# A change to a kernel

A Trainium2 kernel in Tile. Each change is traced through the code before it is run; then its result is given, and at the end why.

## The inputs

From the reference program:

~~~python
D_MODEL = 1024
BATCH = 1
SEQ = 512
DEPTH = 1
MEM_LEN = 256
HEAD_DIM = 64
NSA_HEADS = 8
NSA_KV_HEADS = 2
NSA_GROUP = NSA_HEADS // NSA_KV_HEADS
SB_HEADS = 8
MIX_WIDTH = (NSA_HEADS + SB_HEADS) * HEAD_DIM
CMP_LEN = 32
CMP_STRIDE = 16
CMP_HIDDEN = 256
SEL_BLOCK = 64
SEL_TOPK = 16
WINDOW = 512
Q_BLOCK = 128
ROT_DIM = HEAD_DIM // 4
ROPE_THETA = 500000.0
MEM_HEADS = 4
D_FF = 2816
NORM_EPS = 1e-6
NEG = -1e30
FORCE_SCORE = 1e4
KV_W = NSA_KV_HEADS * HEAD_DIM
IN_SPLITS = [NSA_HEADS * HEAD_DIM, KV_W, KV_W, KV_W, KV_W, KV_W, KV_W, NSA_HEADS * 3,
             SB_HEADS * HEAD_DIM, SB_HEADS * HEAD_DIM, SB_HEADS * HEAD_DIM]
IN_COLS = sum(IN_SPLITS)
kernel_name = "hymba_nsa_stickbreak_macaron_memory"
~~~

The reference program's inputs, by name, type and shape:

~~~text
x: float32 [1, 512, 1024]
mem: float32 [1, 256, 1024]
positions: int32 [1, 512]
ffn1_norm: float32 [1, 1024]
ffn1_wg: float32 [1, 1024, 2816]
ffn1_wu: float32 [1, 1024, 2816]
ffn1_wd: float32 [1, 2816, 1024]
mix_norm: float32 [1, 1024]
w_in: float32 [1, 1024, 2840]
nsa_q_norm: float32 [1, 64]
nsa_kc_norm: float32 [1, 64]
nsa_ks_norm: float32 [1, 64]
nsa_kw_norm: float32 [1, 64]
cmp_pos_k: float32 [1, 32, 64]
cmp_w1_k: float32 [1, 2048, 256]
cmp_w2_k: float32 [1, 256, 64]
cmp_pos_v: float32 [1, 32, 64]
cmp_w1_v: float32 [1, 2048, 256]
cmp_w2_v: float32 [1, 256, 64]
w_out: float32 [1, 1024, 1024]
mem_x_norm: float32 [1, 1024]
mem_kv_norm: float32 [1, 1024]
mem_wq: float32 [1, 1024, 256]
mem_wk: float32 [1, 1024, 256]
mem_wv: float32 [1, 1024, 256]
mem_q_norm: float32 [1, 64]
mem_k_norm: float32 [1, 64]
mem_wo: float32 [1, 256, 1024]
ffn2_norm: float32 [1, 1024]
ffn2_wg: float32 [1, 1024, 2816]
ffn2_wu: float32 [1, 1024, 2816]
ffn2_wd: float32 [1, 2816, 1024]
~~~

## The kernel

This version passes the check below. Parts that the changes do not touch are left out, as marked.

~~~python
import numpy as np
from contextlib import ExitStack
import concourse.bass as bass
import concourse.tile as tile
from concourse import mybir
F32 = mybir.dt.float32
F32R = mybir.dt.float32r
I32 = mybir.dt.int32
AF = mybir.ActivationFunctionType
OP = mybir.AluOpType
AX = mybir.AxisListType
P = 128
T = 512
D = 1024
ND = D // P
DFF = 2816
NF = DFF // P
MEM = 256
HD = 64
# ... lines 20 to 29 left out
BANKS = {"mm": 2, "at": 5, "sm": 1}
NRAW, NW = 4, 15
KEPT = {"wn": 0, "mq": 0, "mo": 0}
# ... lines 33 to 37 left out
C_ID, C_ONE, C_BD, C_ROT = (i * P for i in range(4))
C_CMA = 4 * P
C_CMK = C_CMA + NT * 32
C_FRQ = C_CMK + NT * 32
N_CONST = C_FRQ + 1
R_ID, R_TRI, R_NONE, R_SBM, R_NSM = (i * P for i in range(5))
G_F1, G_MIX, G_MX, G_MKV, G_F2, G_Q, G_KC, G_KS, G_KW, G_MQ, G_MK = 0, 8, 16, 24, 32, 40, 41, 42, 43, 44, 45
# ... lines 45 to 51 stand in the diff
UNITS = [("1g", NF), ("1u", NF), ("1d", ND * len(GROUPS)), ("vs", 4), ("sq", 4), ("sk", 4), ("ks", 1), ("kw", 1), ("vg", 4),
         ("kc", 1), ("vc", 1), ("qn", 4), ("ws", 4), ("mk", 2), ("mv", 2), ("wn", 4), ("mq", 2), ("mo", 2),
         ("2g", NF), ("2u", NF), ("2d", ND * len(GROUPS))]
UNIT_AT = {n: sum(k for _, k in UNITS[:i]) for i, (n, _) in enumerate(UNITS)}
MIDDLE = """sb_proj.1 sb_values nsa_values sb_proj.0 sb_head.0.1 rope sb_head.0.0 nsa_key.1 nsa_key.0 sb_head.1.0 sb_proj.2
sb_head.2.0 sb_head.2.1 sb_proj.3 sb_head.3.0 cmp_mlp.0 cmp_mlp.1 cmp_keys mem_norm sb_head.3.1 cmp_values nsa_query.1
nsa_query.2 nsa_query.3 nsa_query.0 nsa_scores.0.1 nsa_compressed.0 nsa_out.0.1 sb_head.1.1 wout_sb nsa_scores.1.0
nsa_compressed.1 nsa_scores.1.1 nsa_out.1.1 mem_keys nsa_scores.0.0 mem_values nsa_out.0.0 nsa_out.1.0 wout_nsa.0
mem_query.0.0 mem_head.0.0.1 mem_query.0.1 mem_head.0.0.0 nsa_compressed.2 mem_head.0.1.1 mem_head.0.1.0 mem_out.0
right.0.0 nsa_scores.2.1 right.0.1 nsa_scores.2.0 right.0.3 right.0.2 nsa_compressed.3 gate.12 nsa_out.2.1 gate.10
nsa_scores.3.0 nsa_scores.3.1 gate.14 nsa_out.2.0 nsa_out.3.1 nsa_out.3.0 gate.13 gate.1 wout_nsa.1 mem_query.1.1
mem_query.1.0 mem_head.1.0.1 gate.16 gate.11 mem_head.1.0.0 mem_head.1.1.1 mem_head.1.1.0 gate.20 mem_out.1 gate.9
right.1.2 gate.17 gate.19 right.1.0 right.1.1 gate.8 right.1.3 gate.15 gate.6 gate.21 gate.18"""
FREQS = np.float32(500000.0) ** (-np.arange(0, 16, 2, dtype=np.float32) / np.float32(16))
def _constants():
    c = np.zeros((P, N_CONST), np.float32)
    r = np.arange(P)
    c[:, C_ID:C_ID + P] = np.eye(P)
# ... lines 70 to 91 left out
    __slots__ = ("idx", "eng", "call", "calls", "ns", "deps", "users", "tiles", "new", "table", "port", "nbytes", "columns", "prio", "part", "missing",
                 "ready", "start", "end")
class Planner:
# ... lines 95 to 107 left out
    def __init__(self, tc):
# ... lines 109 to 111 left out
        self.ops = []
        self.slots = {}
# ... lines 114 to 118 left out
        self.first = {}
        self.bias = 0
        self.part = 0
        self.after = None
    def tile(self, t, tag, bufs, psum=False, keep=0):
        n = t.tensor.name
        self.slots[n] = tag
        self.limit[tag] = bufs
        self.keep[tag] = keep
        if psum:
            self.psum.add(n)
        return t
    def box(self, ap):
# ... lines 132 to 137 left out
        width = 1 + sum(abs(s) * (k - 1) for s, k in dims[1:])
        return n, p0, p0 + dims[0][1], c0, c0 + width
    def cost(self, eng, method, out, ins, args, kw):
        n = 1
        for s in out.shape[1:]:
            n *= s
# ... lines 144 to 151 stand in the diff
        if eng == "vector":
            if method == "reciprocal":
                return 65 + 6.3 * n
            if method == "tensor_reduce":
# ... lines 156 to 159 left out
            fast = method in ("tensor_copy", "tensor_scalar", "memset") and not src_psum
            return 65 + (0.52 if fast else 1.04) * n
        if eng == "gpsimd":
            return 60 + (2.3 if method == "tensor_tensor" else 1.16) * n
        return 50
    def shares(self, eng, method, ins):
        if eng == "gpsimd":
            return method != "memset"
# ... lines 168 to 170 left out
        return wide >= (1 if method in ("tensor_copy", "tensor_scalar") else 2)
    def on(self, kind, method, *args):
        calls = []
        for e in ENGINES[kind].split():
            a = args
            if method == "scale":
                out, src, factor = args
                a = (out, src, factor, 1.0, OP.mult, OP.mult)
            if method == "abs":
                out, src = args
                if e == "scalar":
# ... lines 182 to 187 stand in the diff
                calls.append((e, "activation", (out, src, AF.Copy), {}))
            else:
                calls.append((e, "activation", (out, src, AF.Copy), {"scale": factor}))
        self.add_any(calls)
    def add(self, eng, method, args, kw):
        self.add_any([(eng, method, args, kw)])
    def add_any(self, calls):
        op = Op()
        op.idx = len(self.ops)
        op.part = self.part
        op.prio = op.idx + self.bias
        op.calls = {}
        op.port = {}
        for eng, method, args, kw in calls:
            out = args[0]
            ins = [a for a in args[1:] if hasattr(a, "tensor")]
            ins += [a for k, a in kw.items() if k != "accum_out" and hasattr(a, "tensor")]
            op.calls[eng] = (method, args, kw, self.cost(eng, method, out, ins, args, kw))
            op.port[eng] = self.shares(eng, method, ins)
        eng, method, args, kw = calls[0]
        out = args[0]
        ins = [a for a in args[1:] if hasattr(a, "tensor")]
        ins += [a for k, a in kw.items() if k != "accum_out" and hasattr(a, "tensor")]
# ... lines 211 to 223 left out
        op.deps, op.users, op.tiles, op.new = set() if self.after is None else {self.after}, [], [], []
        for aps, write in ((ins, False), (outs, True)):
            for ap in aps:
                n, p0, p1, c0, c1 = self.box(ap)
                acc = self.access.setdefault(n, [])
                keep = []
                for a in acc:
                    i, w, q0, q1, d0, d1 = a
                    over = q0 < p1 and p0 < q1 and d0 < c1 and c0 < d1
                    if over and (write or w) and i != op.idx:
                        op.deps.add(i)
                    if not (write and p0 <= q0 and q1 <= p1 and c0 <= d0 and d1 <= c1):
                        keep.append(a)
                keep.append((op.idx, write, p0, p1, c0, c1))
                self.access[n] = keep
                if n in self.slots and n not in op.tiles:
                    op.tiles.append(n)
                    self.uses[n] = self.uses.get(n, 0) + 1
                    if n not in self.first:
                        self.first[n] = op.idx
                        op.new.append(n)
        self.ops.append(op)
    def order(self):
        for op in self.ops:
            for d in op.deps:
                self.ops[d].users.append(op.idx)
        hold = {}
        for _ in range(TRIES):
            out = self.attempt(hold)
            if out is not None:
                return out
        raise RuntimeError("the plan is stuck")
# ... lines 256 to 271 stand in the diff
        busy = {e: 0.0 for e in engines}
        events = []
        def push(op):
            for e in op.calls:
                heapq.heappush(heaps[e], (op.prio, op.idx))
        for op in ops:
            if op.missing == 0:
                push(op)
        table, dma_free, now, out = "e", 0.0, 0.0, []
# ... lines 281 to 304 stand in the diff
            return True
        while len(out) < len(ops):
            for e in engines:
                while busy[e] <= now:
                    skipped, got = [], None
                    while heaps[e]:
                        item = heapq.heappop(heaps[e])
                        if started[item[1]]:
                            continue
                        if fits(ops[item[1]]) and (not ops[item[1]].port[e] or port.get(e, 0) <= now):
                            got = ops[item[1]]
                            break
                        skipped.append(item)
                        if len(skipped) > SKIP:
                            break
                    for item in skipped:
                        heapq.heappush(heaps[e], item)
                    if got is None:
# ... lines 323 to 330 stand in the diff
                    if op.table is not None and op.table != table:
                        table = op.table
                        ns += self.TABLE_NS
                    if e == "tensor":
                        tick = int(now / self.TICK_NS)
                        if columns.get(tick - 1, 0) < self.TICK_COLUMNS:
                            ns *= 2
                        columns[tick] = columns.get(tick, 0) + op.columns
# ... lines 339 to 345 left out
                    heapq.heappush(events, (op.end, 0, op.idx))
                    if op.end != busy[e]:
                        heapq.heappush(events, (busy[e], 2, op.idx))
                    out.append(op)
# ... lines 350 to 363 stand in the diff
                if kind == 0:
                    op = ops[i]
                    for n in op.tiles:
                        left[n] -= 1
                        if left[n] == 0:
                            heapq.heappush(events, (now + self.FREE_NS, 3, self.slots[n]))
                    for u in op.users:
                        v = ops[u]
# ... lines 372 to 382 left out
                elif kind == 1:
                    push(ops[i])
                elif kind == 3:
                    free[i] += 1
                if events and events[0][0] <= now:
                    _, kind, i = heapq.heappop(events)
# ... lines 389 to 400 left out
    def emit(self, op):
        method, args, kw = op.call
        return getattr(getattr(self.nc, op.eng), method)(*args, **kw)
class Kernel:
    def __init__(self, ctx, tc, xT, memT, pos, gains, const, conste, ws, wraw, pe, w2, out):
# ... lines 406 to 411 left out
        self.cp = ep(tc.tile_pool(name="const", bufs=1))
        self.wp = ep(tc.tile_pool(name="weights", bufs=3))
        self.sp = ep(tc.tile_pool(name="big", bufs=NBIG))
        self.mp = ep(tc.tile_pool(name="small", bufs=4))
# ... lines 416 to 421 left out
    def t2(self, dt=F32, shape=(P, T)):
        t = self.sp.tile(list(shape), dt, tag="t2", name=self.name("t"))
        return self.nc.tile(t, "t2", NBIG, keep=KEEP)
    def ps(self, tag="mm", shape=(P, T)):
        bufs = BANKS[tag]
        t = self.pp.tile(list(shape), F32, tag=tag, name=self.name("p"), bufs=bufs)
        return self.nc.tile(t, tag, bufs, psum=True)
    def small(self, shape, tag="s", bufs=4):
        t = self.mp.tile(list(shape), F32, tag=tag, name=self.name("s"), bufs=bufs)
        return self.nc.tile(t, tag, bufs)
    def wtile(self, tag, dt, bufs, shape=(P, T)):
        t = self.wp.tile(list(shape), dt, tag=tag, name=self.name(tag), bufs=bufs)
        return self.nc.tile(t, tag, bufs, keep=None)
# ... lines 435 to 437 left out
        raw = self.wtile("raw", F32, NRAW, (P, 1024))
# ... lines 439 to 442 left out
    def wsplit(self, src, tile=None):
        nc = self.nc
        w = src.shape[-1]
        hi, lo = [self.wtile("w", F32R, NW)[:, :w] if tile is None else tile(F32R)[:, :w] for _ in range(2)]
# ... lines 447 to 452 left out
        raw = self.load(name, i)
# ... lines 454 to 462 left out
        raw = self.wtile("raw", F32, NRAW, (P, 1024))
        self.nc.sync.dma_start(raw, self.wraw[i])
        return raw
    def mm3(self, out, w, x, first, last):
        nc = self.nc
        nc.tensor.matmul(out, w[0], x[0], start=first, stop=False, skip_group_check=True)
        nc.tensor.matmul(out, w[0], x[1], start=False, stop=False, skip_group_check=True)
        nc.tensor.matmul(out, w[1], x[0], start=False, stop=last, skip_group_check=True)
    def split(self, src, hi, lo, kind="copy"):
# ... lines 472 to 477 stand in the diff
        y, t = self.t2()[:pn, :w], self.t2()[:pn, :w]
        nc.scalar.activation(t, ps, AF.Ln, bias=self.eps[:pn], scale=1.0 / n)
        nc.scalar.activation(y, t, AF.Exp, scale=-0.5)
        nc.scalar.activation(t, y, AF.Square, scale=n ** -0.5)
        nc.vector.scalar_tensor_tensor(t, ps, n * EPS, t, OP.add, OP.mult)
        nc.vector.scalar_tensor_tensor(out, t, -3.0, y, OP.add, OP.mult)
    def setup(self):
# ... lines 485 to 488 left out
        self.one = self.cp.tile([P, 1], F32, name="one")
# ... lines 490 to 495 left out
        ps = self.ps("sm")[:, :P]
        for _ in range(NWARM):
            nc.tensor.matmul(ps, zero, zero, start=True, stop=True)
        nc.sync.dma_start(self.g, self.gains_d)
        self.x = [self.t2() for _ in range(ND)]
        raw = self.ahead["1g", 0] = self.wtile("raw", F32, NRAW, (P, 1024))
# ... lines 502 to 504 left out
        for d in range(1, ND):
            nc.sync.dma_start(self.x[d], self.xT[d])
            if d == 4:
                raw = self.ahead["1u", 0] = self.wtile("raw", F32, NRAW, (P, 1024))
# ... lines 509 to 515 stand in the diff
        nc.vector.tensor_scalar(self.gh[:, G_MQ - G_Q:G_MQ - G_Q + 1], self.g[:, G_MQ:G_MQ + 1], -0.5 * HD ** -0.5,
                                None, OP.mult)
        nc.vector.tensor_scalar(self.gm, self.g[:, :G_Q], -0.5, None, OP.mult)
        e = self.wtile("raw", F32, NRAW, (P, 1024))
        nc.sync.dma_start(e[:, :5 * P], self.conste_d)
        nc.scalar.activation(self.cr, e[:, :5 * P], AF.Copy)
    def norm_block(self, src, gcol, hi, lo, acc, first):
        nc = self.nc
        g = self.g[:, gcol:gcol + 1]
        nc.scalar.activation(hi, src, AF.Copy, scale=g)
        nc.vector.scalar_tensor_tensor(lo, src, g, hi.bitcast(F32), OP.mult, OP.subtract)
        self.square(src, acc, first)
    def square(self, src, acc, first):
        nc = self.nc
        if first:
            nc.scalar.activation(acc, src, AF.Square)
        else:
            sq = self.t2()[:, :src.shape[-1]]
            nc.scalar.activation(sq, src, AF.Square)
            nc.on("norm", "tensor_tensor", acc, acc, sq, OP.add)
    def norm_rstd(self, acc, out):
        w = acc.shape[-1]
        ps = self.ps("sm")[:, :w]
        self.nc.tensor.matmul(ps, self.c[:, C_ONE:C_ONE + P], acc, start=True, stop=True)
        self.rstd(ps, D, out)
    def norm_x(self, gcol):
        hs = []
        acc = self.t2()
# ... lines 544 to 550 left out
    def proj(self, ps, u, hs, first=True, last=True):
# ... lines 552 to 572 left out
        pu = self.ps("at")
# ... lines 574 to 609 left out
        for src, n0, n1 in ((t12, "t1", "t2"), (t34, "t3", "t4")):
# ... lines 611 to 614 left out
    def prod(self, ps, w, B, b, first=True):
# ... lines 616 to 621 left out
        raw = self.load(k + "g", f)
# ... lines 623 to 629 left out
    def wino_up(self, k, f, B, a, gt=None):
# ... lines 631 to 640 left out
        early = gt is not None
        X, Y, Z = self.ps("mm")[:, :H], self.ps("at"), self.ps("at")[:, :H]
        u2, u3 = [self.wtile("half", F32, NHALF, (P, H)) for _ in range(2)]
# ... lines 644 to 674 left out
        raw = self.load(k + "d", c * ND + j, n * P)
        u = [self.wsplit(raw[:, i * P:min(i + 4, n) * P]) for i in range(0, n, 4)]
        ps = self.ps("mm" if j % 2 else "at")
# ... lines 678 to 680 left out
        for part in FEED.split():
# ... lines 682 to 688 left out
    def pair(self):
        return self.t2(F32R), self.t2(F32R)
    def rope_tables(self):
# ... lines 692 to 721 left out
        nc.scalar.activation(k, a, AF.Sin, scale=0.5)
        nc.vector.tensor_tensor(k, k, k, OP.mult)
        nc.vector.tensor_scalar(self.C, k, -2.0, 1.0, OP.mult, OP.add)
    def head_norm(self, src, gcol, dst, rope=None):
        nc = self.nc
        w = src.shape[-1]
        sq = self.t2()[:, :w]
        nc.scalar.activation(sq, src, AF.Square)
        ps = self.ps("sm")[:, :w]
        nc.tensor.matmul(ps, self.c[:, C_BD:C_BD + P], sq, start=True, stop=True)
        r = self.t2()[:, :w]
        self.rstd(ps, HD, r)
        g = self.gh[:, gcol - G_Q:gcol - G_Q + 1]
        if rope is None:
            nc.vector.scalar_tensor_tensor(dst, src, g, r, OP.mult, OP.mult)
            return
        nc.vector.scalar_tensor_tensor(src, src, g, r, OP.mult, OP.mult)
        t = self.t2()[:, :w]
        nc.on("rope", "tensor_tensor", t, src, rope[1], OP.mult)
        pr = self.ps("sm")[:, :w]
        nc.tensor.matmul(pr, self.c[:, C_ROT:C_ROT + P], t, start=True, stop=True)
        nc.on("rope", "tensor_tensor", src, src, rope[0], OP.mult)
        nc.vector.tensor_tensor(dst, pr, src, OP.add)
    def rcol(self, r, n):
# ... lines 746 to 753 stand in the diff
    def v_evac(self, ps, col, dst):
        nc = self.nc
        src = ps.rearrange("p (h d) -> p h d", d=HD)
        nc.scalar.activation(dst[:, :, 0, :], src, AF.Copy, scale=col)
        nc.vector.scalar_tensor_tensor(dst[:, :, 1, :], src, col, dst[:, :, 0, :].bitcast(F32), OP.mult, OP.subtract)
    def sb_values(self, hs, col):
        V = []
        for t, ps in self.token_proj(hs, "vs", T, ["at"] * 4):
            v = []
            for i in range(2):
                v.append(self.t2(F32R).rearrange("p (h a d) -> p h a d", a=2, d=HD))
                self.v_evac(ps[:, i * 256:(i + 1) * 256], col[:, t:t + 1], v[i])
            V.append(v)
        return V
    def sb_proj(self, hs, r, b):
        nc = self.nc
        qk = []
        for which in range(2):
            u = self.unit(("sq", "sk")[which], b)
            ps = self.ps()
            self.proj(ps, u, hs)
            t = self.t2()
            if which == 0:
# ... lines 777 to 785 stand in the diff
        cr = self.cr
        banks = [self.ps("at") for _ in range(3)]
        place = [(0, 0), (1, 0), (2, 0), (1, 384)]
        used = [T, T, 256]
        def reg(kt, q0):
            b, c = place[kt]
# ... lines 792 to 798 stand in the diff
        sh, sl = [], []
        for b in range(3):
            w = used[b]
            t = self.t2()[:, :w]
            nc.on("abs", "abs", t, banks[b][:, :w])
            nc.scalar.activation(t, t, AF.Exp, scale=-1.0)
            nc.scalar.activation(t, t, AF.Ln, bias=1.0)
            nc.vector.scalar_tensor_tensor(t, banks[b][:, :w], 0.0, t, OP.max, OP.add)
            hi, lo = self.t2(F32R)[:, :w], self.t2(F32R)[:, :w]
            self.split(t, hi, lo, "pool copy")
            sh.append(hi)
            sl.append(lo)
        for kt in reversed(range(NT)):
            for k2 in reversed(range(kt, NT)):
                b, c = place[k2]
                w = cr[:, R_TRI:R_TRI + P] if k2 == kt else cr[:, R_NONE:R_NONE + P]
                for s in (sh, sl):
                    nc.tensor.matmul(reg(kt, k2), w, s[b][:, c:c + (NT - k2) * P], start=False,
                                     stop=(k2 == kt and s is sl), skip_group_check=True)
# ... lines 818 to 824 left out
        acc = self.ps("at")
        for kt in range(NT):
# ... lines 827 to 833 left out
    def cmp_mlp(self, ps, r, ui, pei):
        nc = self.nc
        A = self.wtile("raw", F32, NRAW, (P, 2, T))
        nc.sync.dma_start(A[:, :, T - 16:], self.pe_d[pei])
        for g in range(2):
            gp = slice(g * HD, (g + 1) * HD)
            nc.vector.scalar_tensor_tensor(A[:HD, g, :T - 16], ps[gp, :T - 16], -0.5, r[gp, :T - 16], OP.mult, OP.mult)
            nc.vector.scalar_tensor_tensor(A[HD:, g, :T - 16], ps[gp, 16:], -0.5, r[gp, 16:], OP.mult, OP.mult)
        po = [self.ps("at") for _ in range(2)]
# ... lines 843 to 849 left out
        hid = []
        for m in range(2):
# ... lines 852 to 863 left out
            nc.vector.tensor_scalar(t, t, 1.0, None, OP.add)
            nc.vector.reciprocal(t, t)
            nc.vector.tensor_tensor(h, h, t, OP.mult)
            hid.append(h)
        return hid
    def cmp_keys(self, hid):
        nc = self.nc
        nc.after = len(nc.ops) - 1
        ps = self.ps("sm")
        for m in range(2):
            nc.tensor.matmul(ps[:, :64], self.w2[:, m, :P], hid[m].rearrange("p g n -> p (g n)"),
# ... lines 875 to 881 left out
        for g in range(2):
            nc.vector.tensor_copy(rc[:, g * 32:g * 32 + 31], self.C[:, 31::16])
            nc.vector.tensor_copy(rs[:, g * 32:g * 32 + 31], self.S[:, 31::16])
# ... lines 885 to 903 stand in the diff
                nc.tensor.matmul(ps[:32, :HD], hid[m][:, g], self.w2[:, m, P:], start=(m == 0), stop=(m == 1))
            v = self.t2(F32R)
# ... lines 906 to 925 stand in the diff
        nc.scalar.activation(t[:, :256], t[:, :256], AF.Exp)
        nc.on("compressed", "tensor_tensor", tv, tv, mk[:, None, :].to_broadcast([P, 8, 32]), OP.mult)
        sm = self.small([P, 8], tag="sm")
        nc.vector.tensor_reduce(sm, tv, AX.X, OP.add)
        nc.vector.tensor_scalar(sm, sm, 1e-30, None, OP.max)
        nc.vector.reciprocal(sm, sm)
        gv = gates[:, qt].rearrange("p (g b r) -> p b g r", g=2, b=4)
# ... lines 933 to 950 stand in the diff
                nc.vector.tensor_reduce(nm, s[:, :w], AX.X, OP.max, negate=True)
                i = br * 4 + b
                at = i * w % (T // w * w)
                if at == 0:
                    t = self.t2()
                p = t[:, at:at + w]
                nc.scalar.activation(p, s[:, :w], AF.Exp, bias=nm, accum_out=sums[:, i:i + 1])
                ps_all.append(p)
# ... lines 959 to 963 left out
        for i in range(8):
            nc.on("softmax", "scale", ps_all[i], ps_all[i], sums[:, i:i + 1])
        return ps_all
    def nsa_out(self, qt, g, tv, ps_all, V, vc, o):
# ... lines 968 to 980 stand in the diff
                for b in range(4):
                    nc.tensor.transpose(pt[:, b * P:(b + 1) * P], ps_all[br * 4 + b][:, kt * P:(kt + 1) * P],
                                        self.c[:, C_ID:C_ID + P])
                hi, lo = self.t2(F32R), self.t2(F32R)
                self.evac_split(pt, hi, lo)
                v = V[kt][:, br * 2 + g].rearrange("p a d -> p (a d)")
                last = kt == qt and br == 1
                nc.tensor.matmul(acc, v, hi, start=False, stop=False, skip_group_check=True)
                nc.tensor.matmul(acc, v, lo, start=False, stop=last, skip_group_check=True)
        t2 = self.t2()
        nc.scalar.activation(t2[:HD], acc[HD:], AF.Copy)
        nc.vector.tensor_tensor(o[gp], acc[:HD].rearrange("p (b q) -> p b q", b=4),
                                t2[:HD].rearrange("p (b q) -> p b q", b=4), OP.add)
    def evac_split(self, ps, hi, lo):
        nc = self.nc
        nc.scalar.activation(hi, ps, AF.Copy)
        nc.vector.tensor_tensor(lo, ps, hi.bitcast(F32), OP.subtract)
    def mem_norm(self):
        nc = self.nc
        hi = [self.t2(F32R) for _ in range(4)]
        lo = [self.t2(F32R) for _ in range(4)]
        hs = [(hi[d // 2][:, d % 2 * MEM:(d % 2 + 1) * MEM], lo[d // 2][:, d % 2 * MEM:(d % 2 + 1) * MEM])
              for d in range(ND)]
        acc = self.t2()[:, :MEM]
        for d in range(ND):
            m = self.t2()[:, :MEM]
            nc.sync.dma_start(m, self.memT[d])
            self.norm_block(m, G_MKV + d, hs[d][0], hs[d][1], acc, d == 0)
        r = self.t2()[:, :MEM]
        self.norm_rstd(acc, r)
        return hs, r
    def mem_keys(self, hs, r):
        nc = self.nc
        k = []
        for b in range(2):
            u = self.unit("mk", b)
            ps = self.ps()[:, :MEM]
            self.proj(ps, u, hs)
            t = self.t2()[:, :MEM]
# ... lines 1020 to 1028 stand in the diff
        V = []
        for t, ps in self.token_proj(hs, "mv", MEM, ["mm"] * 2):
            v = self.t2(F32R).rearrange("p (h a d) -> p h a d", a=2, d=HD)
            self.v_evac(ps, col[:, t:t + 1], v)
            V.append(v)
        return V
    def mem_query(self, hs, r, b):
        nc = self.nc
        w = r.shape[-1]
        ps = self.ps()[:, :w]
        self.proj(ps, self.unit_of("mq", b), hs)
# ... lines 1040 to 1056 stand in the diff
        sm = self.small([P, 2], tag="msm")
        p = self.t2()
        for i in range(2):
            nc.scalar.activation(p[:, i * MEM:(i + 1) * MEM], sv[:, i], AF.Exp, bias=nm[:, i:i + 1],
                                 accum_out=sm[:, i:i + 1])
        nc.vector.reciprocal(sm, sm)
        for i in range(2):
            pi = p[:, i * MEM:(i + 1) * MEM]
            nc.on("softmax", "scale", pi, pi, sm[:, i:i + 1])
        pt = self.ps("at")
        for kt in range(2):
            for i in range(2):
                nc.tensor.transpose(pt[:, kt * HT + i * P:kt * HT + (i + 1) * P],
                                    p[:, i * MEM + kt * P:i * MEM + (kt + 1) * P], self.c[:, C_ID:C_ID + P])
        hi, lo = self.t2(F32R), self.t2(F32R)
        self.evac_split(pt, hi, lo)
        a = self.ps("at")[:, :HT]
        for kt in range(2):
            v = V[kt].rearrange("p a d -> p (a d)")
            nc.tensor.matmul(a, v, hi[:, kt * HT:(kt + 1) * HT], start=(kt == 0), stop=False)
            nc.tensor.matmul(a, v, lo[:, kt * HT:(kt + 1) * HT], start=False, stop=(kt == 1))
        t2 = self.t2()[:, :HT]
        nc.scalar.activation(t2[:HD], a[HD:], AF.Copy)
        nc.vector.tensor_tensor(ot[hp], a[:HD], t2[:HD], OP.add)
    def mem_out(self, o, half, acc):
        nc = self.nc
        HT = T // 2
        hc = slice(half * HT, (half + 1) * HT)
        for j in range(ND):
            ps = self.ps("mm" if j % 2 else "at")[:, :HT]
            for b in range(2):
# ... lines 1088 to 1091 left out
                s = slice(n % 4 * P, (n % 4 + 1) * P)
                self.mm3(ps, (h[:, s], l[:, s]), o[b], b == 0, b == 1)
            nc.vector.tensor_tensor(self.x[j][:, hc], ps, self.x[j][:, hc], OP.add)
            self.square(self.x[j][:, hc], acc[:, hc], j == 0)
    def nsa_key(self, hs, r, name, gcol):
        ps = self.ps()
        self.proj(ps, self.unit(name), hs)
# ... lines 1099 to 1116 stand in the diff
        gates = self.cp.tile([P, NT, 24], F32, name="gates")
        for t, ps in self.token_proj(hs, "vg", 280, ["mm", "mm", "at", "at"]):
            v = self.t2(F32R).rearrange("p (h a d) -> p h a d", a=2, d=HD)
            self.v_evac(ps[:, :256], col[:, t:t + 1], v)
            VN.append(v)
# ... lines 1122 to 1124 left out
        nc.vector.tensor_scalar(gates, gates, 1.0, None, OP.add)
        nc.vector.reciprocal(gates, gates)
        return VN, gates
    def wout_sb(self, osb):
        u = None
        for j in range(ND):
# ... lines 1131 to 1134 left out
            self.nc.vector.tensor_tensor(self.x[j], ps, self.x[j], OP.add)
    def wout_nsa(self, oh, half):
        HT = T // 2
        hc = slice(half * HT, (half + 1) * HT)
        osn = [tuple(a[:, b % 2] for a in oh[half][b // 2]) for b in range(4)]
        nhs = []
        acc = self.t2()[:, :HT]
        u = None
        for j in range(ND):
# ... lines 1144 to 1148 left out
            self.nc.vector.tensor_tensor(x, ps, x, OP.add)
            t = self.t2(F32R).rearrange("p (a q) -> p a q", a=2)
            self.norm_block(x, G_MX + j, t[:, 0], t[:, 1], acc, j == 0)
            nhs.append((t[:, 0], t[:, 1]))
        r = self.t2()[:, :HT]
        self.norm_rstd(acc, r)
        return nhs, r
    def middle(self, hs, r):
        nc = self.nc
        HT = T // 2
# ... lines 1159 to 1161 left out
        oh = [[tuple(self.t2(F32R).rearrange("p (b q) -> p b q", b=2) for _ in range(2)) for _ in range(2)]
              for _ in range(2)]
        facc, fr = self.t2(), self.t2()
        B, early = {}, {}
        def rope():
            self.rope_tables()
        def sb_values():
            d["vs"] = self.sb_values(hs, col)
        def sb_proj(b):
# ... lines 1171 to 1177 stand in the diff
                self.split(d["o", b], *osb[b])
        def nsa_key(i):
            kk[i] = self.nsa_key(hs, r, ("ks", "kw")[i], (G_KS, G_KW)[i])
        def nsa_values():
            d["vn"], d["gates"] = self.nsa_values(hs, col)
        def cmp_mlp(i):
# ... lines 1184 to 1187 left out
            self.proj(ps, self.unit(("kc", "vc")[i]), hs)
            d["hid", i] = self.cmp_mlp(ps, r, 4 * i, i)
        def cmp_keys():
            d["kc"] = self.cmp_keys(d["hid", 0])
        def cmp_values():
            d["vc"] = self.cmp_values(d["hid", 1])
        def nsa_query(b):
            q[b] = self.nsa_query(hs, r, b)
        def nsa_compressed(qt):
            d["tv", qt] = self.nsa_compressed(qt, [q[b] for b in range(4)], d["kc"], d["gates"])
# ... lines 1198 to 1200 left out
        def nsa_out(qt, g):
            self.nsa_out(qt, g, d["tv", qt], d["s", qt, g], d["vn"], d["vc"], d["no", qt])
            d["nd", qt] = d.get(("nd", qt), 0) + 1
            if d["nd", qt] == 2:
                qh = slice((qt % 2) * P, (qt % 2 + 1) * P)
                for i in range(2):
                    hi, lo = oh[qt // 2][i]
                    self.split(d["no", qt][:, 2 * i:2 * i + 2], hi[:, :, qh], lo[:, :, qh])
# ... lines 1209 to 1213 left out
        def mem_keys():
            d["mk"] = self.mem_keys(*d["mn"])
        def mem_values():
            d["mv"] = self.mem_values(*d["mn"])
        def wout_nsa(half):
            assert d["ws"] and d["nd", 2 * half] == d["nd", 2 * half + 1] == 2
            d["mh", half] = self.wout_nsa(oh, half)
        def mem_query(half, b):
# ... lines 1222 to 1228 stand in the diff
                self.split(d["mt", half, b], *o)
        def mem_out(half):
            self.mem_out([d["mo", half, b] for b in range(2)], half, facc)
            hc = slice(half * HT, (half + 1) * HT)
            self.norm_rstd(facc[:, hc], fr[:, hc])
            d["mr", half] = True
        def right(half, i):
            assert d["mr", half]
            self.right(B, G_F2, fr, half, i)
        def gate(f):
            early[f] = self.wino_gate("2", f, B)
        for part in MIDDLE.split():
            name, *index = part.split(".")
            nc.part += 1
            locals()[name](*[int(i) for i in index])
        nc.part += 1
        return B, early
    def run(self):
# ... lines 1247 to 1249 left out
        As = [self.pair() for _ in range(NF)]
        B, early, n, m = {}, {}, 0, 0
        for part in FIRST.split():
# ... lines 1253 to 1261 left out
        hs, acc = [self.pair() for _ in range(ND)], self.t2()
# ... lines 1263 to 1269 left out
        B, early = self.middle(hs, r)
# ... lines 1271 to 1282 left out
def _stream(f):
    w_in = f["w_in"][0]
    qn, kc, vc, ks, vs, kw, vw, gt, qs, kS, vS = np.split(w_in, np.cumsum([512] + [128] * 6 + [24, 512, 512]), axis=1)
# ... lines 1286 to 1321 left out
    raw = []
# ... lines 1323 to 1334 left out
def kernel(**inputs):
# ... lines 1336 to 1338 left out
    arrays, args = {}, []
    for name, a in _arrays(inputs).items():
        arrays[f"in_{name}_dram"] = a
        args.append(nc.dram_tensor(f"in_{name}_dram", a.shape, mybir.dt.from_np(a.dtype), kind="ExternalInput").ap())
    args.append(nc.dram_tensor("out_0_dram", (ND, P, T), F32, kind="ExternalOutput").ap())
# ... lines 1344 to 1348 left out
~~~

## The check

Each version is built for the chip and then run in the instruction-level simulator with its race detector on. The run must end, and the outputs must be finite and agree with the reference within bounds. A version can fail by a data race, a semaphore race, a deadlock, NaN or inf, wrong values, a read of memory that it has not written, or a refusal by the build. The simulator fills memory that was never written with NaN and refuses most reads of bytes that still belong to an earlier tile. Tile gives a tile its slot at its first write; tiles of one tag take their slots in the order in which the code first writes them, while other ready work may be reordered; a deadlock over slots is found when the kernel is built. The race detector takes semaphore waits and drains, with what follows from them, as order. Queue order serves between TensorE's matmuls and transposes, except in the row-tile case below; on another engine it does not order a compute instruction's write after an earlier compute instruction's read, whatever the distance. It also counts as data races, when nothing orders them, two engines on one PSUM bank and 32-partition quadrant, reads included; two matmuls from different row tiles of one tiling mode into one bank and quadrant; and two Pool instructions in which different Q7 cores both read or both write the same 16 partitions, the cores being counted from each operand's start partition. A wait on an engine's compute instruction covers its earlier compute instructions. Most reads of SBUF or PSUM bytes last written under another tensor's name are refused, padding included.

## Change 1, to the kernel above

~~~diff
--- before.py
+++ after.py
@@ -45,7 +45,8 @@
 N_GAIN = 46
 ENGINES = {"weight": "scalar", "weight low": "vector", "weight sum": "vector", "right": "vector gpsimd",
            "right copy": "scalar", "copy": "scalar", "low": "vector", "pool copy": "scalar", "norm": "vector gpsimd",
-           "rope": "gpsimd", "compressed": "vector", "softmax": "gpsimd", "abs": "vector scalar"}
+           "rope": "gpsimd", "compressed": "vector", "softmax": "gpsimd", "abs": "vector scalar",
+           "double": "vector scalar gpsimd"}
 GROUPS = 8, 8, 6
 FEED = """1 0 4 7 2 3 5 6 8 0.1 0.0 9 11 0.3 0.4 13 12 0.2 10 0.5 16 14 0.6 15 0.7 17 1.0 1.5 18 1.6 20 1.1 1.4 19 1.3
 1.2 21 2.2 2.0 2.1 2.5 1.7 2.3 2.7 2.4 2.6"""
@@ -144,8 +145,8 @@
         src_psum = any(a.tensor.name in self.psum for a in ins)
         if eng == "tensor":
             if method == "transpose" or ins[0].dtype == F32R:
-                return max(109, n / 2.4 + 3)
-            return max(214, n / 0.6 + 5)
+                return max(109, n / 2.4 + 13)
+            return max(214, n / 0.6 + 90)
         if eng == "scalar":
             extra = 93 * sum(hasattr(kw.get(k), "tensor") for k in ("bias", "scale"))
             return 95 + 0.833 * n + extra + (60 if kw.get("accum_out") is not None else 0)
@@ -182,6 +183,8 @@
                     calls.append((e, "activation", (out, src, AF.Abs), {}))
                 else:
                     calls.append((e, "tensor_scalar", (out.bitcast(I32), src.bitcast(I32), 2 ** 31 - 1, None, OP.bitwise_and), {}))
+            elif method == "tensor_copy" and e == "scalar":
+                calls.append((e, "activation", (*args, AF.Copy), {}))
             elif e != "scalar":
                 calls.append((e, "tensor_scalar" if method == "scale" else method, a, {}))
             elif factor == 1.0:
@@ -256,16 +259,19 @@
     def attempt(self, hold):
         import heapq
         ops = self.ops
+        last = {}
         for op in ops:
             op.missing = len(op.deps)
             op.ready = 0.0
+            last[op.part] = op.idx
         free = dict(self.limit)
         left = dict(self.uses)
         waiting = {}
         for op in ops:
             for n in op.new:
-                waiting.setdefault(self.slots[n], []).append(op.idx)
+                waiting.setdefault(self.slots[n], []).append(n)
         head = {t: 0 for t in waiting}
+        opened = set()
         started = [False] * len(ops)
         engines = ("tensor", "scalar", "vector", "gpsimd", "sync")
         heaps = {e: [] for e in engines}
@@ -281,24 +287,27 @@
         columns = {}
         port = {}
         def fits(op):
-            if op.new and op.part in hold and not started[hold[op.part]]:
+            new = [n for n in op.tiles if n not in opened]
+            if not new:
+                return True
+            if op.part in hold and not started[hold[op.part]]:
                 return False
             need = {}
-            for n in op.new:
+            for n in new:
                 need[self.slots[n]] = need.get(self.slots[n], 0) + 1
             for t, k in need.items():
                 w = waiting[t]
-                while head[t] < len(w) and started[w[head[t]]]:
+                while head[t] < len(w) and w[head[t]] in opened:
                     head[t] += 1
-                if w[head[t]] != op.idx:
+                if w[head[t]] not in new:
                     if t in BANKS and free["t2"] < ROOM:
                         return False
                     if self.keep[t] is not None:
                         k += self.keep[t]
                     else:
                         i = head[t]
-                        while w[i] != op.idx and k <= free[t]:
-                            k += not started[w[i]]
+                        while w[i] not in new and k <= free[t]:
+                            k += w[i] not in opened
                             i += 1
                 if free[t] < k:
                     return False
@@ -323,8 +332,10 @@
                         break
                     op = got
                     started[op.idx] = True
-                    for n in op.new:
-                        free[self.slots[n]] -= 1
+                    for n in op.tiles:
+                        if n not in opened:
+                            opened.add(n)
+                            free[self.slots[n]] -= 1
                     op.eng = e
                     op.call = op.calls[e][:3]
                     ns = op.calls[e][3]
@@ -350,14 +361,21 @@
             if len(out) == len(ops):
                 break
             if not events:
-                late = min(i for h in heaps.values() for i in h if not started[i[1]] and ops[i[1]].part not in hold)
-                tags = {self.slots[n] for n in ops[late[1]].new}
-                early = [op for op in out if op.part > ops[late[1]].part and op.part not in hold
-                         and any(self.slots[n] in tags and left[n] for n in op.new)]
-                if not early:
+                blocked = [ops[i] for _, i in sorted({i for h in heaps.values() for i in h}) if not started[i]]
+                blocked.append(ops[self.first[next(n for n in waiting["t2"] if n not in opened)]])
+                opener = {}
+                for op in out:
+                    for n in op.tiles:
+                        opener.setdefault(n, op.part)
+                for late in blocked:
+                    tags = {self.slots[n] for n in late.tiles if n not in opened}
+                    early = [part for n, part in opener.items() if self.slots[n] in tags and left[n] and part > late.part
+                             and hold.get(part, 0) < last[late.part]]
+                    if early:
+                        hold[max(early)] = last[late.part]
+                        break
+                else:
                     raise RuntimeError("the plan is stuck")
-                part = max(op.part for op in early)
-                hold[part] = max(op.idx for op in ops if op.part == ops[late[1]].part)
                 return None
             now, kind, i = heapq.heappop(events)
             while True:
@@ -472,6 +490,24 @@
         nc = self.nc
         nc.on(kind, "scale", hi, src, 1.0)
         nc.on("low", "tensor_tensor", lo, src, hi.bitcast(F32), OP.subtract)
+    def stack(self, src, j, out):
+        nc = self.nc
+        a, b = slice(j * HD, (j + 1) * HD), slice((1 - j) * HD, (2 - j) * HD)
+        nc.on("copy", "scale", out[a], src[a], 1.0)
+        nc.on("low", "tensor_tensor", out[b], src[a], out[a].bitcast(F32), OP.subtract)
+        return out
+    def double(self, src, j, hi, lo):
+        nc = self.nc
+        a, b = slice(j * HD, (j + 1) * HD), slice((1 - j) * HD, (2 - j) * HD)
+        nc.on("copy", "scale", hi[a], src[a], 1.0)
+        nc.on("low", "tensor_tensor", lo[a], src[a], hi[a].bitcast(F32), OP.subtract)
+        for t in (hi, lo):
+            nc.on("double", "tensor_copy", t[b], t[a].bitcast(F32))
+        return hi, lo
+    def mm2(self, out, x, k, first, last):
+        nc = self.nc
+        nc.tensor.matmul(out, x, k[0], start=first, stop=False, skip_group_check=True)
+        nc.tensor.matmul(out, x, k[1], start=False, stop=last, skip_group_check=True)
     def rstd(self, ps, n, out):
         nc = self.nc
         pn, w = ps.shape
@@ -509,7 +545,7 @@
                 nc.sync.dma_start(raw, self.ws[UNIT_AT["1u"]])
         nc.sync.dma_start(self.c, self.const_d)
         nc.bias = 0
-        nc.vector.memset(self.one, -0.5)
+        nc.vector.tensor_scalar(self.one, self.c[:, C_ID:C_ID + 1], -0.5, None, OP.mult)
         nc.vector.memset(self.eps, EPS)
         nc.vector.tensor_scalar(self.gh, self.g[:, G_Q:], -0.5, None, OP.mult)
         nc.vector.tensor_scalar(self.gh[:, G_Q - G_Q:1], self.g[:, G_Q:G_Q + 1], -0.5 * HD ** -0.5, None, OP.mult)
@@ -746,8 +782,8 @@
         nc = self.nc
         ps = self.ps("sm")
         for t in range(n):
-            nc.tensor.matmul(ps[:, t:t + 1], r[0:1, t * P:(t + 1) * P], self.one[0:1, 0:1],
-                             start=(t == 0), stop=(t == n - 1), skip_group_check=True)
+            nc.tensor.matmul(ps[:, t:t + 1], r[:, t * P:(t + 1) * P], self.one, start=(t == 0), stop=(t == n - 1),
+                             skip_group_check=True)
         out = self.small([P, NT], tag="rcol", bufs=2)
         nc.vector.tensor_copy(out[:, :n], ps[:, :n])
         return out
@@ -777,9 +813,10 @@
                 nc.vector.scalar_tensor_tensor(t, ps, -0.5 * HD ** -0.5, r, OP.mult, OP.mult)
             else:
                 nc.vector.scalar_tensor_tensor(t, ps, -0.5, r, OP.mult, OP.mult)
-            hi, lo = self.pair()
-            self.split(t, hi, lo)
-            qk.append((hi, lo))
+            if which == 0:
+                qk.append([self.stack(t, j, self.t2(F32R)) for j in range(2)])
+            else:
+                qk.append([self.double(t, j, *self.pair()) for j in range(2)])
         return qk
     def sb_head(self, q, k, V, h, hp, o):
         nc = self.nc
@@ -792,7 +829,9 @@
             return banks[b][:, c + (q0 - kt) * P:c + (NT - kt) * P]
         for kt in range(NT):
             ks = slice(kt * P, (kt + 1) * P)
-            self.mm3(reg(kt, kt), (k[0][hp, ks], k[1][hp, ks]), (q[0][hp, kt * P:], q[1][hp, kt * P:]), kt < 3, False)
+            for i in range(2):
+                nc.tensor.matmul(reg(kt, kt), k[i][:, ks], q[:, kt * P:], start=kt < 3 and i == 0, stop=False,
+                                 skip_group_check=True)
             b, c = place[kt]
             nc.tensor.matmul(banks[b][:, c:c + P], cr[:, R_ID:R_ID + P], cr[:, R_SBM:R_SBM + P],
                              start=False, stop=False, skip_group_check=True)
@@ -885,19 +924,15 @@
         nc.after = None
         kf = self.t2()
         self.head_norm(t[:, :64], G_KC, kf[:, :64], rope=(rc, rs))
-        kb = self.t2()
+        k = self.t2(F32R)[:, :P].rearrange("p (g a n) -> p g a n", g=2, a=2)
+        self.split(kf[:, :64].rearrange("p (g n) -> p g n", g=2), k[:, :, 0], k[:, :, 1])
+        return k
+    def cmp_values(self, hid):
+        nc = self.nc
+        out = self.t2(F32R).rearrange("p (k n) -> p k n", k=4)
         nc.after = len(nc.ops) - 1
-        nc.vector.memset(kb[:, :64], 0.0)
+        nc.vector.memset(out.bitcast(F32), 0.0)
         nc.after = None
-        for g in range(2):
-            gp = slice(g * HD, (g + 1) * HD)
-            nc.vector.tensor_copy(kb[gp, g * 32:(g + 1) * 32], kf[gp, g * 32:(g + 1) * 32])
-        hi, lo = self.t2(F32R), self.t2(F32R)
-        self.split(kb[:, :64], hi[:, :64], lo[:, :64])
-        return hi[:, :64], lo[:, :64]
-    def cmp_values(self, hid):
-        nc = self.nc
-        out = []
         for g in range(2):
             ps = self.ps("sm")
             for m in range(2):
@@ -906,20 +941,24 @@
             t = self.t2()
             nc.vector.tensor_copy(t[:32, :HD], ps[:32, :HD])
             self.split(t[:32, :HD], v[:32, :HD], v[:32, HD:P])
-            out.append(v[:32, :P])
+            for a in range(2):
+                k = 2 * a + g
+                nc.on("double", "tensor_copy", out[32 * k:32 * k + 32, k], v[:32, :P].bitcast(F32))
         return out
     def nsa_compressed(self, qt, q, kc, gates):
         nc = self.nc
         qs = slice(qt * P, (qt + 1) * P)
         pc = self.ps("at")
-        for b in range(4):
-            self.mm3(pc[:, b * 64:(b + 1) * 64], (q[b][0][:, qs], q[b][1][:, qs]), kc, b == 0, b == 3)
-        pcv = pc[:, :256].rearrange("p (h n) -> p h n", n=32)
+        for h in range(8):
+            nc.tensor.matmul(pc[:, h * 64:(h + 1) * 64], q[h // 2][h % 2][:, qs], kc[:, h % 2].rearrange("p a n -> p (a n)"),
+                             start=(h == 0), stop=(h == 7), skip_group_check=True)
+        pcv = pc.rearrange("p (h a n) -> p h a n", a=2, n=32)
         ma = self.c[:, C_CMA + qt * 32:C_CMA + qt * 32 + 32]
         mk = self.c[:, C_CMK + qt * 32:C_CMK + qt * 32 + 32]
         t = self.t2()
         tv = t[:, :256].rearrange("p (h n) -> p h n", n=32)
-        nc.vector.tensor_tensor(tv, pcv, ma[:, None, :].to_broadcast([P, 8, 32]), OP.add)
+        nc.vector.tensor_tensor(tv, pcv[:, :, 0], ma[:, None, :].to_broadcast([P, 8, 32]), OP.add)
+        nc.vector.tensor_tensor(tv, pcv[:, :, 1], tv, OP.add)
         mx = self.small([P, 8], tag="mx")
         nc.vector.tensor_reduce(mx, tv, AX.X, OP.max)
         nc.vector.tensor_tensor(tv, tv, mx[:, :, None].to_broadcast([P, 8, 32]), OP.subtract)
@@ -933,18 +972,22 @@
         nc.vector.tensor_tensor(sm.rearrange("p (b g) -> p b g", g=2), sm.rearrange("p (b g) -> p b g", g=2),
                                 gv[:, :, :, 0], OP.mult)
         nc.on("compressed", "tensor_tensor", tv, tv, sm[:, :, None].to_broadcast([P, 8, 32]), OP.mult)
-        return tv
+        pt = self.ps("at")[:, :256]
+        for i in range(2):
+            nc.tensor.transpose(pt[:, i * P:(i + 1) * P], t[:, i * P:(i + 1) * P], self.c[:, C_ID:C_ID + P])
+        out = self.t2(F32R).rearrange("p (a n) -> p a n", a=2)
+        self.evac_split(pt, out[:, 0], out[:, 1])
+        return out
     def nsa_scores(self, qt, g, q, k, gates):
         nc = self.nc
         w = (qt + 1) * P
         qs = slice(qt * P, (qt + 1) * P)
-        gp = slice(g * HD, (g + 1) * HD)
         sums = self.small([P, 8], tag="sums")
         ps_all = []
         for br in range(2):
             for b in range(4):
                 s = self.ps("at")
-                self.mm3(s[:, :w], (q[b][0][gp, qs], q[b][1][gp, qs]), (k[br][0][gp, :w], k[br][1][gp, :w]), True, False)
+                self.mm2(s[:, :w], q[b][g][:, qs], [a[:, :w] for a in k[br][g]], True, False)
                 nc.tensor.matmul(s[:, qt * P:w], self.cr[:, R_ID:R_ID + P], self.cr[:, R_NSM:R_NSM + P],
                                  start=False, stop=True, skip_group_check=True)
                 nm = self.small([P, 1], tag="nm", bufs=8)
@@ -968,13 +1011,11 @@
         nc = self.nc
         gp = slice(g * HD, (g + 1) * HD)
         acc = self.ps("at")
-        pt = self.ps("at")
-        for b in range(4):
-            nc.tensor.transpose(pt[:32, b * P:(b + 1) * P], tv[:, b * 2 + g], self.c[:, C_ID:C_ID + P])
-        hi, lo = self.t2(F32R), self.t2(F32R)
-        self.evac_split(pt[:32], hi[:32], lo[:32])
-        nc.tensor.matmul(acc, vc[g], hi[:32], start=True, stop=False, skip_group_check=True)
-        nc.tensor.matmul(acc, vc[g], lo[:32], start=False, stop=False, skip_group_check=True)
+        av = acc.rearrange("p (i a q) -> p i a q", i=2, a=2)
+        for a in range(2):
+            for part in range(2):
+                nc.tensor.matmul(av[:, :, a], vc[:, 2 * a + g], tv[:, part].rearrange("p (i q) -> p i q", i=2),
+                                 start=(a == 0 and part == 0), stop=False, skip_group_check=True)
         for kt in range(qt + 1):
             for br in range(2):
                 pt = self.ps("at")
@@ -1020,9 +1061,9 @@
             nc.vector.scalar_tensor_tensor(t, ps, -0.5, r, OP.mult, OP.mult)
             d = self.t2()[:, :MEM]
             self.head_norm(t, G_MK, d)
-            kh, kl = self.t2(F32R)[:, :MEM], self.t2(F32R)[:, :MEM]
-            self.split(d, kh, kl)
-            k.append((kh, kl))
+            for j in range(2):
+                t = self.t2(F32R)
+                k.append(self.double(d, j, t[:, :MEM], t[:, MEM:]))
         return k
     def mem_values(self, hs, r):
         col = self.rcol(r, 2)
@@ -1040,17 +1081,15 @@
         t, d = self.t2()[:, :w], self.t2()[:, :w]
         nc.vector.scalar_tensor_tensor(t, ps, -0.5, r, OP.mult, OP.mult)
         self.head_norm(t, G_MQ, d)
-        hi, lo = self.t2(F32R)[:, :w], self.t2(F32R)[:, :w]
-        self.split(d, hi, lo)
-        return hi, lo
+        q = self.t2(F32R).rearrange("p (j q) -> p j q", j=2)
+        return [self.stack(d, j, q[:, j]) for j in range(2)]
     def mem_head(self, q, k, V, j, ot):
         nc = self.nc
         HT = T // 2
         hp = slice(j * HD, (j + 1) * HD)
         s = self.ps("at")
         for i in range(2):
-            qs = slice(i * P, (i + 1) * P)
-            self.mm3(s[:, i * MEM:(i + 1) * MEM], (q[0][hp, qs], q[1][hp, qs]), (k[0][hp], k[1][hp]), i == 0, i == 1)
+            self.mm2(s[:, i * MEM:(i + 1) * MEM], q[:, i * P:(i + 1) * P], k, i == 0, i == 1)
         sv = s.rearrange("p (i n) -> p i n", i=2)
         nm = self.small([P, 2], tag="mnm")
         nc.vector.tensor_reduce(nm, sv, AX.X, OP.max, negate=True)
@@ -1099,18 +1138,14 @@
         t, d = self.t2(), self.t2()
         self.nc.vector.scalar_tensor_tensor(t, ps, -0.5, r, OP.mult, OP.mult)
         self.head_norm(t, gcol, d, rope=(self.C, self.S))
-        hi, lo = self.pair()
-        self.split(d, hi, lo)
-        return hi, lo
+        return [self.double(d, g, *self.pair()) for g in range(2)]
     def nsa_query(self, hs, r, b):
         ps = self.ps()
         self.proj(ps, self.unit("qn", b), hs)
         t, d = self.t2(), self.t2()
         self.nc.vector.scalar_tensor_tensor(t, ps, -0.5, r, OP.mult, OP.mult)
         self.head_norm(t, G_Q, d, rope=(self.C, self.S))
-        hi, lo = self.pair()
-        self.split(d, hi, lo)
-        return hi, lo
+        return [self.stack(d, g, self.t2(F32R)) for g in range(2)]
     def nsa_values(self, hs, col):
         nc = self.nc
         VN = []
@@ -1171,7 +1206,8 @@
             d["p", b] = self.sb_proj(hs, r, b)
             d["o", b] = self.t2()
         def sb_head(b, j):
-            self.sb_head(*d["p", b], d["vs"], 2 * b + j, slice(j * HD, (j + 1) * HD), d["o", b])
+            q, k = d["p", b]
+            self.sb_head(q[j], k[j], d["vs"], 2 * b + j, slice(j * HD, (j + 1) * HD), d["o", b])
             d["done", b] = d.get(("done", b), 0) + 1
             if d["done", b] == 2:
                 osb[b] = self.pair()
@@ -1222,7 +1258,7 @@
             d["mq", half, b] = self.mem_query(*d["mh", half], b)
             d["mt", half, b] = self.t2()[:, :HT]
         def mem_head(half, b, j):
-            self.mem_head(d["mq", half, b], d["mk"][b], [v[:, b * 2 + j] for v in d["mv"]], j, d["mt", half, b])
+            self.mem_head(d["mq", half, b][j], d["mk"][b * 2 + j], [v[:, b * 2 + j] for v in d["mv"]], j, d["mt", half, b])
             d["md", half, b] = d.get(("md", half, b), 0) + 1
             if d["md", half, b] == 2:
                 d["mo", half, b] = o = tuple(self.t2(F32R)[:, :HT] for _ in range(2))
~~~

### Trace

1. The hunks in diff order.
 - `ENGINES` gains `"double": "vector scalar gpsimd"`.
 - `cost` changes two TensorE constants.
 - `on` gains a ScalarE form of `tensor_copy`.
 - `attempt` tracks tiles by name in `opened` and reworks `hold`.
 - `stack`, `double` and `mm2` are new; `stack` and `double` act on t2 tiles in 64-partition halves.
 - `self.one` becomes column 0 of the identity times -0.5, and `rcol` contracts 128 rows.
 - `sb_proj` and `sb_head` use stacked queries and doubled keys, in the same "at" banks.
 - `cmp_keys` returns [128, g, a, 32], and `cmp_values` returns a [128, 4, 128] tile with zeros.
 - `nsa_compressed` fills a 512-column bank, transposes and splits. `nsa_scores` uses `mm2`. `nsa_out` uses four matmuls.
 - The `mem_*`, `nsa_key` and `nsa_query` parts return per-half operands, and the callers index them.

2. `on`: for `tensor_copy` on ScalarE, `(*args, AF.Copy)` gives (out, in, Copy). The branch stands before any use of `factor`, so no undefined name is met. On vector and gpsimd the call is `tensor_copy(out, in)`. The operands are SBUF throughout, so Pool may take them.

3. Planner: can the slot count disagree with real first writes? `free` now drops for every tile in `op.tiles` not in `opened`, at the op that really comes first in `out`. A slot returns only when `left[n] == 0`. Emission in `out` order therefore never needs more slots than are free. `w[head[t]] not in new` compares names with names, and `new` is never empty there. `hold` only grows, by `hold.get(part, 0) < last[late.part]`. Whether the t2 total fits `NBIG` rests on left-out lines; keys now cost four tiles per projection instead of two. No cycle shows in print.

4. `self.one`: `self.c` is loaded by the DMA two lines earlier, so the read is of written bytes. Column 0 of the identity is 1 at partition 0, giving -0.5 there and 0 elsewhere. `rcol` then yields -0.5·r[0, t·128+m]. The other rows of `r` are finite, since `norm_rstd` sums with the ones matrix into all partitions. The value is unchanged.

5. `stack` and `double` algebra. For j = 1, `stack` puts q_hi on rows 64–127 and q_lo on rows 0–63. `double` puts k_hi on both halves and k_lo on both halves. `mm2` gives q_hi·k_hi + q_lo·k_hi, then the same with k_lo. Every row is written before the matmul: `out[a]`, `out[b]`, `t[b]`. The `low` op has both inputs at the same start partition, so the Trainium skill's VectorE quadrant hang does not arise.

6. `sb_head`: kt = 0, 1, 2 start banks 0, 1, 2 at i = 0 only. For kt = 3, in bank 1 at column 384, `start` is false. By the Trainium skill's PSUM page the start by kt = 1 cleared that whole bank's bits, so kt = 3, i = 0 overwrites and i = 1 adds. This closes.

7. `cmp_keys` to `nsa_compressed`: the old code took `kf[gp, g*32:...]` from both halves, and values use one `w2[:, m, P:]` for both g. Key weights repeated on both halves are implied, though their packing is left out. For h = 5, g = 1: `kc[:, 1]` holds 32 hi and 32 lo columns, landing at 320–383. Only h = 0 starts the bank; h = 7 ends at 511. The two VectorE adds each have one PSUM input, as that engine requires. Legal.

8. `nsa_out`: t column h·32+n with h = 2b+g. Transpose i takes h = 4i..4i+3, so its row block is 2a+g with b = 2i+a. `vc[:, 2a+g]` is nonzero only on rows 32k..32k+31 with k = 2a+g. `av[:, :, a]` addresses column blocks 2i+a = b. The first trip starts the bank, a = 1 overwrites clear bits, and later trips add over written columns. Correct. The zero rows come from `memset(out.bitcast(F32), 0.0)`, so they are written. Whether a builder check objects to a plain F32 zero feeding an F32R matmul is not shown.

9. Memory heads: `t[:, :MEM]` and `t[:, MEM:]` cover 512 columns, and `d["mk"][b * 2 + j]` runs 0..3 over a list of four. For i = 1, `first` is false into columns 256–511, whose bits i = 0 cleared. This closes.

10. Pool placement of "double". Can Pool get one of these copies? `push` puts the op on all three heaps, and the loop gives it to the first idle engine. There are 16 copies from `sb_proj`, 8 from `nsa_key`, 8 from `mem_keys` and 4 from `cmp_values`. VectorE and ScalarE carry the evacuations and activations around them, while Pool is fixed only for rope and softmax and shares norm. Some copies very probably land on Pool.

11. The cores of such a copy. With j = 1 it reads `t[64:128]` and writes `t[0:64]`. Counted from each operand's start, core 0 reads partitions 64–79 and writes 0–15. With j = 0 core 0 reads 0–15 and writes 64–79. A full-width Pool op, such as `nc.on("rope", "tensor_tensor", t, src, rope[1], OP.mult)`, has core 4 reading and writing 64–79. So different Q7 cores both write 64–79 (j = 0) or both read 64–79 (j = 1). The `cmp_values` copies to `out[32 * k:32 * k + 32, k]` are shifted the same way: for k = 3 core 0 writes 96–111, which belongs to core 6 in a full-width op.

12. Does anything order the two? The Trainium skill's GPSIMD page says consecutive Pool instructions are no barrier between cores: core k starts the next one as soon as its own share ends, and it tells authors to put a wait on the producer's completion semaphore between them. A doubled key copy touches its key tile; a rope, norm or softmax op touches other tiles. No byte is shared, so byte overlap gives no reason to make one wait for the other. An incidental wait through another engine may cover some pairs, but nothing in the diff makes it cover all.

13. Does the check demand shared bytes? It names "the same 16 partitions", in the same list as PSUM bank and quadrant, and includes both-read pairs. Read that way the pair counts without overlap. If overlapping bytes were needed, the copies would close: their tiles are consumed by TensorE, and the slot's next writer waits on that. The old printed Pool ops all start at partition 0, so this hazard is new with the change.

14. Weighing: the arithmetic, accumulation starts, indices and slot counts hold. The planner's success within `NBIG` and the F32 zeros are smaller doubts. The fault most likely met first is a partition-shifted Pool copy beside an unordered full-width Pool op, reported as a data race. It depends on the planner's engine choice and on the partition reading of the rule, so it is likely rather than certain.

Verdict before the run: it fails with a data race (chance of passing: 40 in 100).

### Result

The version passed the check. It also gave the right result on a Trainium2 chip.

## Why change 1 passed

A near version deadlocked:

~~~text
DeadlockException: Deadlock detected!
Tile raw1560_1637 (needed by I-7971, InstDMACopy from kernel.py::411) is waiting for a slot of tag 'raw' of pool 'weights' (bufs=4); all of that tag's slots are held by raw1433_1510, raw1502_1579, raw1517_1594, raw1555_1632.
Tile s1745_1822 (needed by I-7922, InstActivation from kernel.py::411) is waiting for a slot of tag 'sums' of pool 'small' (bufs=4); all of that tag's slots are held by s1352_1429, s1439_1516, s1467_1544, s1532_1609.
If the tiles on a line above must be live at the same time, raise bufs= for their tag or give some of them another tag.
  line 1370, in kernel: with tile.TileContext(nc) as tc:
~~~

From that version to this one:

~~~diff
--- before.py
+++ after.py
@@ -270,6 +270,7 @@
         for op in ops:
             for n in op.new:
-                waiting.setdefault(self.slots[n], []).append(op.idx)
+                waiting.setdefault(self.slots[n], []).append(n)
         head = {t: 0 for t in waiting}
+        opened = set()
         started = [False] * len(ops)
         engines = ("tensor", "scalar", "vector", "gpsimd", "sync")
@@ -287,14 +288,17 @@
         port = {}
         def fits(op):
-            if op.new and op.part in hold and not started[hold[op.part]]:
+            new = [n for n in op.tiles if n not in opened]
+            if not new:
+                return True
+            if op.part in hold and not started[hold[op.part]]:
                 return False
             need = {}
-            for n in op.new:
+            for n in new:
                 need[self.slots[n]] = need.get(self.slots[n], 0) + 1
             for t, k in need.items():
                 w = waiting[t]
-                while head[t] < len(w) and started[w[head[t]]]:
+                while head[t] < len(w) and w[head[t]] in opened:
                     head[t] += 1
-                if w[head[t]] != op.idx:
+                if w[head[t]] not in new:
                     if t in BANKS and free["t2"] < ROOM:
                         return False
@@ -303,6 +307,6 @@
                     else:
                         i = head[t]
-                        while w[i] != op.idx and k <= free[t]:
-                            k += not started[w[i]]
+                        while w[i] not in new and k <= free[t]:
+                            k += w[i] not in opened
                             i += 1
                 if free[t] < k:
@@ -329,6 +333,8 @@
                     op = got
                     started[op.idx] = True
-                    for n in op.new:
-                        free[self.slots[n]] -= 1
+                    for n in op.tiles:
+                        if n not in opened:
+                            opened.add(n)
+                            free[self.slots[n]] -= 1
                     op.eng = e
                     op.call = op.calls[e][:3]
@@ -357,9 +363,13 @@
             if not events:
                 blocked = [ops[i] for _, i in sorted({i for h in heaps.values() for i in h}) if not started[i]]
-                blocked.append(next(ops[i] for i in waiting["t2"] if not started[i]))
+                blocked.append(ops[self.first[next(n for n in waiting["t2"] if n not in opened)]])
+                opener = {}
+                for op in out:
+                    for n in op.tiles:
+                        opener.setdefault(n, op.part)
                 for late in blocked:
-                    tags = {self.slots[n] for n in late.new}
-                    early = [op.part for op in out if op.part > late.part and hold.get(op.part, 0) < last[late.part]
-                             and any(self.slots[n] in tags and left[n] for n in op.new)]
+                    tags = {self.slots[n] for n in late.tiles if n not in opened}
+                    early = [part for n, part in opener.items() if self.slots[n] in tags and left[n] and part > late.part
+                             and hold.get(part, 0) < last[late.part]]
                     if early:
                         hold[max(early)] = last[late.part]
~~~

The place most easily broken is the planner's slot count. Tile gives a slot at a tile's first write in the emitted order. `op.new` marks the first op in traced order. The two differ when writes to disjoint parts have no edge between them: the eight activations with `accum_out=sums[:, i:i+1]`, or in `cmp_mlp` the DMA into `A[:, :, T - 16:]` and the products for g = 0 into `A[:HD, g, :T - 16]`; for g = 1 the printed `box` span overlaps the DMA's, so an edge exists.

The near version ran `for n in op.new:` with `free[self.slots[n]] -= 1`. A later-traced writer could start first and take a real slot that the plan had not charged. Its build stopped with an `InstActivation` waiting for tag `sums` and an `InstDMACopy` waiting for tag `raw`, all four slots of each held. Those tags fit these two sites; the exact pair is likely, since the message does not name the early writers.

The passing version charges at the first start: `if n not in opened:`, `opened.add(n)`, then the decrement. `fits` tests the same unopened tiles, so `hold` and the queue apply to whichever op really opens a tile, and the stuck branch uses `opener`. The deciding rule, slot at first write, comes from Tile; the message shows its breach. Which opening orders the passing plan chose is not printed.

The trace in hindsight. The verdict was wrong, through steps 10, 12 and 14; step 11 counts the cores rightly. Step 10 moved from a list of allowed engines to "Some copies very probably land on Pool". The printed loop tries `("tensor", "scalar", "vector", "gpsimd", "sync")` in that order at each tick and gives Pool what is ready when it is idle, so the engine is not settled by print. Step 10 also left out `"right": "vector gpsimd"` among the work Pool shares.

Step 13 then chose the reading in which the pair need not touch the same bytes; the check's words allow it, and the run does not settle it. Step 14 joined an unproved placement and an unproved lack of order into the likeliest fault. The hazard of different cores on the same 16 partitions stays real; step 12 showed no unordered pair, only that tiles differ. The run does not tell whether copies went to Pool or were ordered.

Step 3 stated the right charge, "at the op that really comes first in `out`", but did not test it on `sums` or `A`, where traced and planned first writes can differ. Its "keys now cost four tiles per projection instead of two" is false for `mem_keys`, which still takes two t2 tiles for them per projection. Steps 4 to 9 hold on recount.

To carry over. In a planner that reorders ops before Tile allocates, check that a slot is charged at the first write in planned order, especially for tiles written in disjoint parts. A list of candidate engines does not establish a Pool core conflict.
